# A change to a kernel

A Trainium2 kernel in raw Bass. Each change is traced through the code before it is run; then its result is given, and at the end why.

## The inputs

From the reference program:

~~~python
D_MODEL = 1024
BATCH = 1
SEQ = 512
DEPTH = 1
DEC_BATCH = 1
DEC_SEQ = 64
PAST_LEN = 512
CHUNK = 64
EPS = 1e-6
MIX_W = D_MODEL
SSD_W = MIX_W // 2
S5_W = MIX_W - SSD_W
SSD_HEAD_DIM = 64
SSD_HEADS = SSD_W // SSD_HEAD_DIM
SSD_GROUPS = 2
SSD_STATE = 128
CONV_K = 4
CONV_CH = SSD_W + 2 * SSD_GROUPS * SSD_STATE
S5_GROUP_CH = 16
S5_GROUPS = S5_W // S5_GROUP_CH
S5_STATE = 64
N_PROJ = SSD_W + CONV_CH + SSD_HEADS + S5_W
MEM_LEN = 256
X_HEADS = 4
X_HEAD_DIM = D_MODEL // X_HEADS
N_EXPERT_GROUPS = 4
EXPERTS_PER_GROUP = 8
N_EXPERTS = N_EXPERT_GROUPS * EXPERTS_PER_GROUP
TOP_K_INNER = 2
EXPERT_FF = 256
kernel_name = "hymba_ssd_s5_memxattn_hmoe_stream_step"
~~~

The reference program's inputs, by name, type and shape:

~~~text
x_prompt: float32 [1, 512, 1024]
x_sample: float32 [1, 64, 1024]
cache_conv: float32 [1, 1, 3, 1024]
state_ssd: float32 [1, 1, 8, 64, 128]
state_s5_re: float32 [1, 1, 32, 64]
state_s5_im: float32 [1, 1, 32, 64]
cache_mem_k: float32 [1, 1, 256, 4, 256]
cache_mem_v: float32 [1, 1, 256, 4, 256]
mem_prompt: float32 [1, 256, 1024]
norm_mix: float32 [1, 1024]
w_in: float32 [1, 1024, 2056]
conv_w: float32 [1, 4, 1024]
conv_b: float32 [1, 1024]
dt_bias: float32 [1, 8]
a_log: float32 [1, 8]
d_skip: float32 [1, 8]
ssd_norm: float32 [1, 512]
s5_a_re: float32 [1, 32, 64]
s5_a_im: float32 [1, 32, 64]
s5_log_dt: float32 [1, 32]
s5_b_re: float32 [1, 32, 64, 16]
s5_b_im: float32 [1, 32, 64, 16]
s5_c_re: float32 [1, 32, 16, 64]
s5_c_im: float32 [1, 32, 16, 64]
s5_d: float32 [1, 32, 16]
s5_w_glu: float32 [1, 512, 512]
w_out: float32 [1, 1024, 1024]
norm_x: float32 [1, 1024]
norm_mem: float32 [1, 1024]
w_q: float32 [1, 1024, 1024]
w_k: float32 [1, 1024, 1024]
w_v: float32 [1, 1024, 1024]
w_o: float32 [1, 1024, 1024]
norm_ffn: float32 [1, 1024]
w_router_group: float32 [1, 1024, 4]
b_router_group: float32 [1, 4]
w_router_expert: float32 [1, 1024, 4, 8]
b_router_expert: float32 [1, 4, 8]
w_gate: float32 [1, 32, 1024, 256]
w_up: float32 [1, 32, 1024, 256]
w_down: float32 [1, 32, 256, 1024]
norm_final: float32 [1024]
~~~

## The kernel

This version passes the check below. Parts that the changes do not touch are left out, as marked.

~~~python
from contextlib import ExitStack
import concourse.bass as bass
from concourse import mybir
ALU = mybir.AluOpType
ACT = mybir.ActivationFunctionType
AX = mybir.AxisListType
F32 = mybir.dt.float32
I32 = mybir.dt.int32
U32 = mybir.dt.uint32
P = 128
D = 1024
KD = D // P
NP, NS = 512, 64
T = NP + NS
TOK = [(0, 128), (128, 128), (256, 128), (384, 128), (512, 64)]
NT = len(TOK)
HALF = T // 2
EPS = 1e-6
SSD_W, S5_W = 512, 512
HEADS, HD, NST = 8, 64, 128
CONV_K, CONV_CH = 4, 1024
N_PROJ = 2056
COL_Z, COL_XBC, COL_DT, COL_U = 0, 512, 1536, 1544
GRP, GC, SN = 32, 16, 64
Q8 = 8
NJ = T // Q8
PAIRS = GRP // 2
SUP = NJ // 8
MEM, XH, XD = 256, 4, 256
NG, EG, NE, FF = 4, 8, 32, 256
CW = 256
SLOTS = 6
CONV_COLS = 3 + NP + 3 + NS
# ... lines 34 to 40 stand in the diff
PASSES = -(-T // CAP)
SETS = 5
BODY = 4
SKIP = float(1 << 12)
FAR = -1e30
O_STEP = NT + 2
Q_FILL = {0: [(4, 0), (5, 0)], 1: [(6, 0)], 2: [(7, 0)], 3: [(4, 1)], 4: [(5, 1)], 5: [(6, 1)], 6: [(7, 1)]}
LATE = [4, 0, 1, 2, 3]
BY_PE = [2, 3]
Q_FIRST = [(m, h) for m in range(4) for h in range(2)][1:]
TWO_PI = 6.283185307179586
PI_A, PI_B, PI_C = 6.28125, 0.0019350051879882812, 3.0199159819e-07
MAGIC = 12582912.0
AS_GIVEN = ["x_prompt", "x_sample", "cache_mem_v", "norm_x", "norm_ffn", "norm_final", "w_gate", "w_up", "w_down"]
RETURNED = [("y_prompt", (1, NP, D)), ("y_sample", (1, NS, D)), ("conv", (P, 48)), ("ssd", (2, P, HEADS * HD)),
            ("s5", (P, 64)), ("mem_k", (P, KD * MEM)), ("mem_v", (MEM, D))]
def plan_psum():
    plan = []
    def add(stage, who, *index):
        plan.append((stage, index, who))
    add("u", "dve", 0, 0)
    add("u", "dve", 1, 0)
    add("xss", "act", 0)
    add("u", "dve", 2, 0)
    add("xss", "act", 1)
    add("u", "dve", 3, 0)
    for m in range(4):
        add("u", "dve", m, 1)
    for m in range(4):
        for h in range(2):
            add("z", "act", m, h)
    for b in range(8):
        add("wT", "dve" if b % 2 else "act", b)
    for b in range(8):
        add("v", "dve", b)
    add("dtf", "act")
    add("tap", "act")
    add("dt", "dve")
    for m in range(8):
        for h in range(2):
            add("xbc", "act", m, h)
    for i in range(5):
        if i < 4:
            for g2 in range(2):
                add("y", "act", i, g2)
        if i >= 1:
            for h in range(2):
                add("yT", "dve", i - 1, h)
    for m in range(4):
        for h in range(2):
            add("glu", "act", m, h)
    add("mss", "act")
    def prep(c):
        add("tot", "act", c)
        add("cs", "act", c)
        for hg in range(2):
            add("seg", "act", c, hg)
        add("cb", "dve", c)
        add("xs", "dve", c)
        add("bt", "act", c)
    prep(0)
    for c in range(NT):
        if c + 1 < NT:
            prep(c + 1)
        if c > 0:
            add("yoff", "dve", c)
        add("ydiag", "dve", c)
        add("state", "dve", c)
        if c < 4:
            add("v_mem", "act", c, 0)
            add("v_mem", "act", c, 1)
    for c in range(2):
        add("k_mem", "act", c, 0)
        add("k_mem", "act", c, 1)
    add("ssq", "dve")
    add("k_mem", "act", 2, 0)
    add("k_mem", "act", 2, 1)
    add("rbc", "dve", 0)
    add("rbc", "dve", 1)
    add("k_mem", "act", 3, 0)
# ... lines 121 to 167 left out
def build(nc, a, o):
# ... lines 169 to 178 left out
    with ExitStack() as ctx:
# ... lines 180 to 309 left out
        before = passing.take(NT, NE)
# ... lines 311 to 395 left out
        gx_copied, gy_copied = sem("gather_index_copied"), sem("scatter_index_copied")
# ... lines 397 to 401 left out
        yo_act, yo_dve = sem("rows_by_act"), sem("rows_by_dve")
# ... lines 403 to 477 left out
        def _(sp):
# ... lines 479 to 573 left out
            def rows_scattered(p):
                first = p * (LAST + 1)
                for b in range(2):
                    sp.wait_ge(scattered[b], 16 * (first + LAST + 1) - 16 * b)
                    sp.sem_inc(rows_seen, 1)
# ... lines 579 to 605 left out
        def _(pool):
# ... lines 607 to 654 left out
                if c >= 2:
                    wait_filled(pool, "state", c - 2)
                pool.tensor_tensor(XDE[b][0:L], XDT[b][0:L],
                                   expo[0:L, b, 0:HEADS].unsqueeze(2).to_broadcast([L, HEADS, HD]), ALU.mult)\
                    .then_inc(xde_ready, 1)
            pool.wait_ge(da_ready, 1)
            wait_filled(pool, "xbc", 7, 1)
            spread_decays(1)
            wait_filled(pool, "y", 3, 1)
            spread_decays(0)
            pool.wait_ge(conv_done, 8)
            skip_product(0)
            skip_product(1)
            for c in range(NT):
                decayed_inputs(c)
                if c + 2 < NT:
                    spread_decays(c + 2)
                    skip_product(c + 2)
            for turn_ in range(DEAL):
                step(pool.iota(iot[:, turn_:CAP:DEAL], [[1, CAP // DEAL]], base=turn_ * (CAP // DEAL),
                               channel_multiplier=0))
            step(pool.iota(iot[:, CAP:CAP + NT], [[P, NT]], base=0, channel_multiplier=1))
            step(pool.iota(iot[:, CAP + NT:CAP + 2 * NT], [[2 * P, NT]], base=0, channel_multiplier=2))
            pool.iota(iot[:, CAP + 2 * NT:], [[-1, NE]], base=NE, channel_multiplier=0).then_inc(iota_ready, 1)
            wait_filled(pool, "pv", 2 * NT - 1)
            for b in range(2):
                pool.memset(xg[b][0:XS], 0.0).then_inc(xg_zero, 1)
            pool.wait_ge(xg_zero, 2)
            pool.wait_ge(f_stored[2], 16)
            pool.memset(last_rows, 0.0).then_inc(last_zeroed, 1)
            for i in range(3):
                pool.wait_ge(f_stored[i], 16 * len(range(i, NT, 3)))
            def gather(n, i, p, reused=True):
                b, N = n % 2, NE * p + 2 * i + n
                if reused:
                    pool.wait_ge(turned_x, N - 1)
                    pool.wait_ge(xT_dve, N - 1)
                    pool.sem_inc(waits_done, 1)
                    pool.tensor_copy(cur_x[0:CAP, b:b + 1], idx_x[0:CAP, bass.ds(2 * i + n, 1)]).then_inc(gx_copied, 1)
                    pool.wait_ge(gx_copied, (NE - 2) * p + 2 * i + (n - 1))
                    pool.sem_inc(waits_done, 1)
                    rows_now = cur_x[0:CAP, b:b + 1]
                else:
                    rows_now = idx_x[0:CAP, n:n + 1]
                pool.indirect_dma_start(
                    out=xg[b][0:CAP], out_offset=None, in_=xf_dram[:, :],
                    in_offset=bass.IndirectOffsetOnAxis(ap=rows_now, axis=0),
                    bounds_check=T - 1, oob_is_err=False).then_inc(gathered[b], 16)
            def scatter(n, i, p, reused=True):
                b, N = n % 2, NE * p + 2 * i + n
                if reused:
                    pool.wait_ge(scattered[b], 16 * (NE // 2) * p + 16 * i + 16 * (n // 2) - fewer(b, p))
                    pool.sem_inc(waits_done, 1)
                pool.tensor_copy(cur_y[0:CAP, b:b + 1], idx_y[0:CAP, bass.ds(2 * i + n, 1)]).then_inc(gy_copied, 1)
                pool.wait_ge(gy_copied, N + 1)
                pool.wait_ge(yo_act, N + 2)
                pool.wait_ge(yo_dve, N + 2)
                pool.sem_inc(waits_done, 1)
                pool.indirect_dma_start(
                    out=y2_dram[:, :], out_offset=bass.IndirectOffsetOnAxis(ap=cur_y[0:CAP, b:b + 1], axis=0),
                    in_=yo[b][0:CAP], in_offset=None,
                    bounds_check=2 * T - 1, oob_is_err=False).then_inc(scattered[b], 16)
            def pool_pass(p):
                again = not isinstance(p, int)
                pool.wait_ge(idx_ready, p + 1)
                pool.sem_inc(waits_done, 1)
                for n in range(3):
                    gather(n, 0, p, reused=n >= 2)
                if not again:
                    pool.wait_ge(last_zeroed, 1)
                    pool.indirect_dma_start(
                        out=y2_dram[:, :], out_offset=bass.IndirectOffsetOnAxis(ap=idx_y[0:CAP, NE - 1:NE], axis=0),
                        in_=last_rows, in_offset=None,
                        bounds_check=2 * T - 1, oob_is_err=False).then_inc(zeros_scattered, 16)
                for n in range(3):
                    gather(n + 3, 0, p)
                    scatter(n, 0, p, reused=again or n >= 2)
                with pool.Fori(0, (NE - 6) // 2) as i:
                    for n in range(3, 5):
                        gather(n + 3, i, p)
# ... lines 735 to 740 stand in the diff
            pool_pass(0)
            overflow_passes(pool, pool_pass)
        @block.tensor
        def _(pe):
            def claim(*key):
                j = job[key]
                if j >= 8:
                    who, m = rank[j - 8]
                    pe.wait_ge(emptied[who], m)
                return banks[j % 8]
            def turn(out, in_):
                m = in_.shape[0]
                return pe.transpose(out, in_, ident[0:m, 0:m])
            def turn_rows(stage, t, first, L):
                for h in range(2):
                    ps = claim(stage, t, h)
                    if h == 0:
                        pe.wait_ge(normed, first + t + 1)
                    for k in range(4):
                        kk = 4 * h + k
                        m = turn(ps[:, P * k:P * k + L], rows[0:L, t % 3, P * kk:P * (kk + 1)])
                    m.then_inc(filled, 1)
            pe.wait_ge(ident_ready, 1)
            def project_half(stage, c, mt, h, x, await_k=None):
                ps = claim(stage, mt, h)
                for k in range(KD):
                    if await_k is not None:
                        await_k(k)
                    m = pe.matmul(ps[:, 0:HALF], slot(c)[:, k, P * (mt % 2):P * (mt % 2 + 1)],
                                  x[:, k, HALF * h:HALF * (h + 1)], start=(k == 0), stop=(k == KD - 1))
                m.then_inc(filled, 1)
            def project(stage, first_chunk, m0, m1, x):
                for mt in range(m0, m1):
                    c = first_chunk + mt // 2
                    wait_chunk(pe, c)
                    for h in range(2):
                        project_half(stage, c, mt, h, x)
            def x_squares_total(h):
                ps = claim("xss", h)
                pe.wait_ge(x_summed, h + 1)
                pe.matmul(ps[:, 0:HALF], ones[:, :], squares[h][:, 0, :], start=True, stop=True).then_inc(filled, 1)
            def gained_ready(h, k):
                if k == 0:
                    pe.wait_ge(gained_dve, 4 * (h + 1))
                if k == 4:
                    pe.wait_ge(gained_act, 4 * (h + 1))
            def project_u(mt, h):
                if (mt, h) == (0, 0):
                    pe.wait_ge(u_first_loaded, 16)
                else:
                    wait_chunk(pe, CH_U + mt // 2)
                ps = claim("u", mt, h)
                for k in range(KD):
                    if mt == 0:
                        gained_ready(h, k)
                    m = pe.matmul(ps[:, 0:HALF], slot(CH_U + mt // 2)[:, k, P * (mt % 2):P * (mt % 2 + 1)],
                                  gained[h][:, k, :], start=(k == 0), stop=(k == KD - 1))
                m.then_inc(filled, 1)
            project_u(0, 0)
            project_u(1, 0)
            pe.wait_ge(ones_ready, 1)
            x_squares_total(0)
            project_u(2, 0)
            x_squares_total(1)
            project_u(3, 0)
            for mt in range(4):
                project_u(mt, 1)
            pe.wait_ge(consts, 1)
            def x_normed_ready(h):
                return lambda k: pe.wait_ge(x_normed, 8 * h + k + 1)
            wait_chunk(pe, CH_Z)
            for h in range(2):
                project_half("z", CH_Z, 0, h, xT, x_normed_ready(h))
            project("z", CH_Z, 1, 4, xT)
            for b in range(8):
                ps = claim("wT", b)
                if b == 0:
                    pe.wait_ge(R_ready, 1)
                for i in range(4):
                    q, ri = 2 * b + i // 2, i % 2
# ... lines 821 to 1175 left out
            pe.matmul(ps[:, 0:NE], ones[:, :], before[:, NT - 1, :], start=True, stop=False)
            for k in range(2):
                m = pe.matmul(ps[:, 0:NE], ones[0:NS, :], ind[0:NS, NT - 1, k, :], start=False, stop=(k == 1))
            m.then_inc(filled, 1)
            for who in ("act", "dve"):
                pe.wait_ge(emptied[who], count[who])
            def turn_x(pp, b):
                pe.wait_ge(gathered[b], 16 * pp + 16)
                for k in range(4):
                    m = turn(banks[b][:, CAP * k:CAP * (k + 1)], xg[b][0:CAP, 4 + k::KD])
                m.then_inc(turned_x, 1)
            def turn_first(pp, p):
                turn_x(pp, 0)
                for k in range(4):
                    m = turn(banks[1][:, CAP * k:CAP * (k + 1)], xg[0][0:CAP, k::KD])
                m.then_inc(first_turned, 1)
            def gate_up(N, n, i, p, reused=True):
                s, b = set_of(n), n % 2
                gate, up = [w.rearrange("p (k n) -> p k n", k=KD) for w in WSET[s][0:2]]
                pe.wait_ge(xT_act, N + 1)
                pe.wait_ge(xT_dve, N + 1)
                if reused:
                    pe.wait_ge(hid_ready, N)
                for part, (w, done) in enumerate(((gate, gate_done), (up, gu_done))):
                    wait_expert_chunk(pe, part, n, i, p)
                    for j in range(2):
                        for k in range(KD):
                            for half in range(2):
                                cols = slice(HD * half, HD * (half + 1))
                                m = pe.matmul(banks[2 + part][cols, CAP * j:CAP * (j + 1)], w[:, k, j::2][:, cols],
                                              xgT[b][:, k, 0:CAP], start=(k == 0), stop=(k == KD - 1))
                    m.then_inc(done, 1)
            def down_rows(N, n, i, p, reused=True):
                s, b = set_of(n), n % 2
                down = WSET[s][2]
                pe.wait_ge(hid_ready, N + 1)
                wait_expert_chunk(pe, 2, n, i, p)
                if reused:
                    pe.wait_ge(yo_act, N)
                    pe.wait_ge(yo_dve, N)
                for r in range(3):
                    for j in range(2):
                        for blk, quarter in [(0, r), (1, r), (2, r), (r, 3)]:
                            m = pe.matmul(down_block(b, blk, quarter), hid[b][:, j, DB * blk:min(CAP, DB * (blk + 1))],
                                          down[:, D * j + CW * quarter:D * j + CW * (quarter + 1)],
                                          start=(j == 0), stop=(j == 1))
                    if r > 0:
                        m.then_inc(dn_done, 1)
            def pe_pass(p):
                again = not isinstance(p, int)
                N0 = NE * p
                if again:
                    pe.wait_ge(oh_ready, p + NT)
                    for t in range(NT):
                        m = slot_table(banks[0], t)
                    m.then_inc(slots_filled, 1)
                pe.wait_ge(idx_ready, p + 1)
                turn_first(N0 // 2 if not again else p * (NE // 2), p)
                gate_up(N0, 0, 0, p, reused=again)
                turn_x(p * (NE // 2), 1)
                if not again:
                    pe.wait_ge(last_chosen, 1)
                    for t, (t0, L) in enumerate(TOK):
                        m = turn(banks[6 + t // 4][0:CAP, t0 % 512:t0 % 512 + L], last_oh[0:L, t, :])
                    m.then_inc(last_turned, 1)
                down_rows(N0, 0, 0, p, reused=again)
                if not again:
                    pe.wait_ge(last_copied, 2)
                gate_up(N0 + 1, 1, 0, p)
                turns = (NE - 4) // BODY
                with pe.Fori(0, turns) as i:
                    for n in range(2, 2 + BODY):
                        turn_x(p * (NE // 2) + i * (BODY // 2) + n // 2, n % 2)
                        if n == 2:
                            down_rows(N0 + i * BODY + 1, BODY + 1, i - 1, p)
                        else:
                            down_rows(N0 + i * BODY + (n - 1), n - 1, i, p)
                        gate_up(N0 + i * BODY + n, n, i, p)
                for n in range(NE - 2, NE):
                    turn_x(p * (NE // 2) + n // 2, n % 2)
                    down_rows(N0 + n - 1, n - 1, 0, p)
                    gate_up(N0 + n, n, 0, p)
                down_rows(N0 + NE - 1, NE - 1, 0, p)
            pe_pass(0)
            overflow_passes(pe, pe_pass)
            pe.wait_ge(diag_ready, 2)
            pe.wait_ge(yo_act, NE + 1)
            pe.wait_ge(yo_dve, NE + 1)
            for n, t in enumerate(LATE):
                t0, L = TOK[t]
                gated = t in BY_PE
                for h in range(2):
                    if n == 4 and h == 0:
                        pe.wait_ge(mix_read, 2)
                    ps, cols = banks[(2 * n + h) % 8], slice(512 * h, 512 * (h + 1))
                    m = pe.matmul(ps[0:L, :], last_mix[:, t0:t0 + L], last_rows[:, cols], start=True, stop=not gated)
                    if gated:
                        if h == 0:
                            pe.wait_ge(y2_loaded[t], 16)
                        for k in range(2):
                            m = pe.matmul(ps[0:L, :], diag[:, k, t, :], y2[t][:, k, cols], start=False, stop=(k == 1))
                    m.then_inc(y2_mixed, 1)
        @block.scalar
        def _(act):
            act.dma_start(s5p[:, :, :].rearrange("p k q -> p (k q)"), a["s5_cols"]).then_inc(par_loaded, 16)
            act.dma_start(cols[:, :], a["cols"]).then_inc(cols_loaded, 16)
            act.dma_start(s5d[:, :], a["s5_d"]).then_inc(par_loaded, 16)
            def copy_out(dst, src, *key, scale=1.0, func=ACT.Copy):
                act.activation(dst, src, func, scale=scale).then_inc(emptied["act"], 1)
            def rstd(n):
                L = norm_len(n)
                act.wait_ge(ms_ready, n + 1)
                act.activation(stat[0:L, n, 16:17], stat[0:L, n, 15:16], ACT.Sqrt).then_inc(rstd_ready, 1)
            def turned(stage, t, dst, t0, L):
                for h in range(2):
                    ps = wait_filled(act, stage, t, h)
                    copy_out(dst[:, 4 * h:4 * h + 4, t0:t0 + L], ps[:, :].rearrange("p (k l) -> p k l", k=4)[:, :, 0:L])
            asks = [0]
            def small(out, in_, func, scale=1.0, last=True):
                if last:
                    asks[0] += 1
                act.activation(out, in_, func, scale=scale).then_inc(small_done, 1)
            def square_x(h):
                for k0 in (0, 4):
                    act.wait_ge(xT_loaded[2 * h + k0 // 4], 16)
                    act.activation(squares[h][:, k0:k0 + 4, :], xT[:, k0:k0 + 4, HALF * h:HALF * (h + 1)], ACT.Square)\
                        .then_inc(x_squared, 1)
            def gain_x(h):
                act.wait_ge(xT_loaded[2 * h + 1], 16)
                for k in range(4, 8):
                    act.activation(gained[h][:, k, :], xT[:, k, HALF * h:HALF * (h + 1)], ACT.Copy,
                                   scale=vecT[:, k, 9:10]).then_inc(gained_act, 1)
            def root(dst, src):
                act.activation(dst, src, ACT.Sqrt, scale=1.0 / D, bias=eps_col[:, :]).then_inc(emptied["act"], 1)
            act.wait_ge(small_ask, 1)
            small(s5s[:, 0, :], s5p[:, 2, :], ACT.Exp)
            act.wait_ge(cols_loaded, 16)
            gain_x(0)
            act.wait_ge(small_ask, 2)
            small(s5s[:, 3, :], s5s[:, 1, :], ACT.Exp)
            square_x(0)
            act.wait_ge(small_ask, 3)
            act.activation(s5s[:, 8, :], s5s[:, 7, :], ACT.Sin)
            small(s5s[:, 9, :], s5s[:, 7, :], ACT.Sin, scale=0.5)
            gain_x(1)
            square_x(1)
            act.wait_ge(s5_loaded, 16 * S5_LOADS)
            act.activation(c_t[:, 1], c_t[:, 0], ACT.Copy, scale=-1.0).then_inc(c_ready, 1)
            act.activation(c_t[:, 2], c_t[:, 2], ACT.Copy, scale=-1.0).then_inc(c_ready, 1)
            act.wait_ge(ident_ready, 1)
            for h in range(2):
                ps = wait_filled(act, "xss", h)
                root(x_rms[:, h, :], ps[:, 0:HALF])
            wait_emptied(act, "u", 3, 1)
            for k in range(Q8 // 2, Q8):
                regroup_u(act, k)
            for mt in range(4):
                for h in range(2):
                    ps = wait_filled(act, "z", mt, h)
                    copy_out(mix[:, mt, HALF * h:HALF * (h + 1)], ps[:, 0:HALF], func=ACT.Silu)
            for b in range(0, 8, 2):
                ps = wait_filled(act, "wT", b)
                copy_out(WT[:, 2 * b:2 * b + 2].rearrange("p q r n -> p (q r n)"), ps[:, :])
            ps = wait_filled(act, "dtf")
            for t, (t0, L) in enumerate(TOK):
                p0, c0 = 32 * (t % 4), P * (t // 4)
                m = act.activation(dtT[:, t0:t0 + L], ps[p0:p0 + HEADS, c0:c0 + L], ACT.Copy)
            m.then_inc(emptied["act"], 1)
            ps = wait_filled(act, "tap")
            for part in range(4):
                m = act.activation(tap[0:32, 4 * part:4 * part + 4, :].rearrange("p k c -> p (k c)"),
# ... lines 1347 to 1518 left out
            def act_expert(pp, b, last=False, reused=True, first_pass=False, less=0):
# ... lines 1520 to 1537 left out
                act.activation(out[0:CAP, 0:512], banks[4 + 2 * b][0:CAP, :], ACT.Copy).then_inc(yo_act, 1)
            def act_pass(p):
                first = p * (LAST + 1)
                again = not isinstance(p, int)
                copy_x(first, 0)
                less = 16 if again else 0
                for b in range(2):
                    act_expert(first, b, reused=again, first_pass=not again, less=less)
# ... lines 1546 to 1548 left out
                for b in range(2):
                    act_expert(first + LAST, b, last=(b == 1), first_pass=not again, less=less)
            act.sem_inc(yo_act, 1)
# ... lines 1552 to 1562 left out
        def _(dve):
# ... lines 1564 to 2068 left out
            def dve_rows(n, i, p, reused=True):
# ... lines 2070 to 2078 left out
                dve.tensor_copy(out[0:CAP, 2 * CW:3 * CW], banks[5 + 2 * b][0:CAP, 0:CW]).then_inc(yo_dve, 1)
# ... lines 2080 to 2105 left out
            def dve_pass(p):
                first = p * (LAST + 1)
                again = not isinstance(p, int)
                if again:
# ... lines 2110 to 2120 left out
                if not again:
                    x.then_inc(idx_ready, 1)
                y = dve.tensor_scalar(idx_y[0:CAP, :], table[0:CAP, NE:2 * NE], SKIP, None, ALU.add)
                if again:
# ... lines 2125 to 2129 left out
                for n in range(2):
                    turn_half(n + 1, 0, p, 0, reused=again or n > 0)
                    if n == 0 and not again:
# ... lines 2133 to 2135 left out
                    dve_rows(n, 0, p, reused=again)
# ... lines 2137 to 2149 left out
            dve.sem_inc(yo_dve, 1)
# ... lines 2151 to 2255 left out
~~~

## The check

Each version is built for the chip and then run in the instruction-level simulator with its race detector on. The run must end, and the outputs must be finite and agree with the reference within bounds. A version can fail by a data race, a semaphore race, a deadlock, NaN or inf, wrong values, a read of memory that it has not written, or a refusal by the build. The simulator fills memory that was never written with NaN and refuses most reads of bytes that still belong to an earlier tile.

## Change 1, to the kernel above

~~~diff
--- before.py
+++ after.py
@@ -34,7 +34,7 @@
 CONV_OUT = CONV_COLS - 3
 SAMPLE_COL = NP + 3
 XC = [0, 128, 256, 384, SAMPLE_COL]
-CAP = 80
+CAP = 65
 DEAL = 5 if CAP % 5 == 0 else 4
 DB = 32
 XS = 96
@@ -735,6 +735,8 @@
                         scatter(n, i, p)
                 for n in range(NE - 3, NE if again else NE - 1):
                     scatter(n, 0, p)
+                if not again:
+                    pool.sem_inc(gy_copied, 1)
                 for b in range(2):
                     pool.wait_ge(scattered[b], 16 * (NE // 2) * p + 16 * (NE // 2) - 16 * b)
                 pool.sem_inc(pass_done, 1)
~~~

### Trace

1. Hunk one sets CAP to 65. This alters DEAL, PASSES, the iota column ranges, the row counts of xg, yo, idx_x, idx_y, cur_x and cur_y, and the columns of banks 0 to 3, 6 and 7 and the rows of down_block. Hunk two adds `pool.sem_inc(gy_copied, 1)` in the pass whose `again` is false, after the last scatter and before the scattered waits.

2. Derived constants. 65 % 5 is 0, so DEAL stays 5. PASSES is ceil(576/65) = 9, where 80 gave 8. `iot[:, turn_:CAP:DEAL]` takes 13 columns for each turn_ from 0 to 4 and the pattern count is CAP // DEAL = 13, so columns 0 to 64 are all written. The next iotas start at 65, 70 and 75, each relative to CAP.

3. Do the PSUM shapes fit? turn_x writes `CAP * k:CAP * (k + 1)` for k 0 to 3, ending at column 260 of 512 fp32. gate_up ends at column 130. The data is fp32, so a start such as column 65 is byte 260, a multiple of 4, which is the alignment the Trainium skill's SBUF page asks for. Each transpose takes 65 input partitions with `ident[0:65, 0:65]`.

4. Does the third down block become empty? `hid[b][:, j, DB * blk:min(CAP, DB * (blk + 1))]` gives 0:32, 32:64 and 64:65. The last has one column, so it is a legal matmul with M = 1; at 64 it would have been empty. down_block's own slice is left out. Both j matmuls of one block run back to back with start at j = 0, and the other blocks' columns or quadrants depend on that hidden slice.

5. Gather memory: `pool.memset(xg[b][0:XS], 0.0)` covers 96 rows, the gather fills at most 65, and turn_x reads 0:CAP. An out-of-bounds index skipped under `oob_is_err=False` therefore leaves zeros or older rows, never unwritten bytes.

6. gy_copied in pass 0. Scatters cover n = 0, 1, 2, then the loop's (3, 4) pairs for i = 0 to 12, which are experts 3 to 28, then 29 and 30 because the range ends at NE - 1. That is 31 copies. Expert 30 waits for 31 and is met by its own copy. The count stands at 31, and the added line makes it 32.

7. In pass 1, expert 0 has N = 32 and `pool.wait_ge(gy_copied, N + 1)` asks 33. Its tensor_copy raises 32 to 33. Without the line the count would stop at 32 and the wait could never be met. A middle trip, N = 47, asks 48 after 48 counts; N = 63 asks 64. Pass 1 does 32 scatters, so pass 2 starts at 64 and asks 65. The guard `if not again` is thus right: only pass 0 is one short.

8. Could the new increment meet a wait too early, or race? The preceding scatter waited for 31, so its copy's increment has landed. The next wait on gy_copied in the queue is pass 1's 33, which still needs that pass's own copy. The increment cannot stand in for it.

9. Do other counts hold if smaller CAP makes an overflow pass run? scattered[0] gets 16 scatters, 256; scattered[1] gets 15, 240. The end wait `256 - 16 * b` fits, and after pass 1 it is 512 and 496, the formula at p = 1. The SP side's rows_scattered, with first = 16p, asks the same numbers. `fewer` is left out.

10. gx_copied increments 30 times a pass, since n = 0 and 1 use idx_x directly; pass 1's n = 2 asks 30 + 1 = 31, met by its own copy. yo_act carries one extra from `act.sem_inc(yo_act, 1)`, so N + 2 means expert N is done. turned_x rises 32 per pass, matching N - 1. gathered[b] asks 16 * pp + 16 with pp = 16p + n // 2, and 16 gathers per buffer per pass meet it.

11. Is cur_y rewritten under a running DMA? In pass 1 every scatter is reused and waits for scattered[b] first; pass 0's end wait had already seen both totals full.

12. Weighing: the riskiest place is an overflow pass that CAP = 65 may start, and its missing count is closed by the added `pool.sem_inc(gy_copied, 1)`. overflow_passes, the DVE table work for later passes and down_block are left out, so some doubt stays. No printed line fails; the forecast is a pass.

Verdict before the run: it passes the check (chance of passing: 73 in 100).

### Result

The version failed with a data race.

~~~text
PsumBankConflict: PSUM bank conflict (core 0): PE WRITE(bank6) and the earlier Activation READ(bank6) both use PSUM bank 6, partitions 0-31, and nothing orders them: the earlier instruction is Activation instruction #1730 and engine PE is only synchronized with Activation instructions through #1727.
Prior Instruction I-5822 : ACT Activation out=[dt.float32@region_r_set+3072:[[4096, 65], [1, 512]]] in=[dt.float32@bank6_set:[[512, 65], [1, 512]], 0, 1, 0] func=ActivationFunctionType.Copy  update:S[rows_by_act]++1
Current Instruction I-5038 :  PE Matmult out=[dt.float32@bank6_set:[[512, 128], [1, 512]]] in=[dt.float32@row_stage_set+2048:[[3072, 65], [1, 512]], dt.float32@row_stage_set+1600:[[3072, 65], [1, 128]]] start_tensor_calc=True stop_tensor_calc=False tile_size=(128, 128) tile_position=(0, 0) 
~~~

## Trying a fix

PE's closing mix writes bank6 while nothing orders it after Activation #1730, whose 65-row copy from bank6 raises `rows_by_act`. That copy fills `region_r_set`, whereas the matmul reads `last_rows` from `row_stage_set`, so it likely is an overflow pass's last `yo[1]` copy. `yo_act` holds one extra count: pass 0 ends at 33, pass 1 at 65. `pe.wait_ge(yo_act, NE + 1)` asks 33 after `overflow_passes`, so pass 0 alone satisfies it. `CAP = 65` likely started that pass. `down_rows` for expert 63 waits only for 63, which means expert 61; its own copies are awaited nowhere. The `yo_dve` wait has the same slip for bank7. A repair can count the passes run; inside `pe_pass`, `N0` carries that count.

~~~diff
--- before.py
+++ after.py
@@ -1259,9 +1259,9 @@
                     gate_up(N0 + n, n, 0, p)
                 down_rows(N0 + NE - 1, NE - 1, 0, p)
+                pe.wait_ge(yo_act, N0 + NE + 1)
+                pe.wait_ge(yo_dve, N0 + NE + 1)
             pe_pass(0)
             overflow_passes(pe, pe_pass)
             pe.wait_ge(diag_ready, 2)
-            pe.wait_ge(yo_act, NE + 1)
-            pe.wait_ge(yo_dve, NE + 1)
             for n, t in enumerate(LATE):
                 t0, L = TOK[t]
~~~

Each pass now ends on PE only after both readers have emptied the down banks: 33 in pass 0, 65 in pass 1. The last `down_rows` has already raised `dn_done`, so the readers can proceed and no cycle arises. Later increments depend on PE work after the wait, so they cannot race with it. The remaining risk is another closing-stage wait, in a left-out part, that also assumes a single pass. Chance of passing: 72 in 100.

The patched version passed the check.

The run confirms that the reported conflict is gone and shows no other; the patched version was not run on a chip. With pass 0 alone the moved waits would ask for the same 33 as before, so the cure shows that an overflow pass ran. The patch cures the fault and keeps the change whole, but it also makes PE wait at the end of each earlier pass, whereas the reported conflict needs the wait only before the tail. A wait at the tail for a signal that rises when the last pass's copies complete would also do. "Awaited nowhere" is false: Pool's `pool.wait_ge(yo_act, N + 2)` awaits those ACT copies; PE does not before the tail writes bank6, if that pass is the last. That the readers wait on `dn_done` rests on left-out lines. A fault at bank7 is not shown: the `yo_dve` wait has the same fixed count, but PE also waits on `y2_loaded[2]` before the tail writes bank7, and the lines that load `y2` are left out.

## Why change 1 failed

A wait for a fixed count does not order work whose increment comes after that count; the printed `wait_ge` lines show this. With pass 0 alone the fixed wait covered every read. By the Trainium skill's PSUM page, a TensorE write meeting a ScalarE read in one bank and quadrant is not arbitrated and raises `PSUM_COLLISION`, so a run on the chip could go wrong too (not run).

The trace in hindsight. The forecast was wrong because no step visited PE's tail after `overflow_passes(pe, pe_pass)`. Step 9 asked whether other counts hold once an overflow pass runs, but tested only the scattered totals. Step 10 worked out that a yo_act value of N + 2 means expert N is done, and did not apply this to the tail's wait. Step 3 checked bank sizes and alignment, not who reuses a bank afterwards. Step 12's "No printed line fails" was therefore false.

Three smaller statements were false, though none caused the failure. Step 1 said that CAP alters DEAL, which stays 5, as step 2 found. It also said that CAP alters the columns of banks 6 and 7; in the printed `banks[6 + t // 4][0:CAP, t0 % 512:t0 % 512 + L]` it sets their rows. Step 4 said that both j matmuls of one block run back to back; in `down_rows` the loop `for j in range(2)` lies outside the loop over blocks, so the matmuls of three other blocks run between them.

Step 12 rightly named an overflow pass as the riskiest place, but weighed there only the missing gy_copied count. That count does close, as steps 6 and 7 found. The same waits stand in the kernel with CAP = 80; there the reads are covered if pass 0 is the only pass, which is likely for its inputs.

To carry over. When a change can make more passes run, recheck every wait after the passes that uses a fixed count: pass 0 may already meet it, and then it does not order the later passes. The last pass's work must be covered by a count that grows with the passes that ran, or by another signal that rises only when that work is done.
